# A change to a kernel

A Trainium2 kernel in Tile. Each change is traced through the code before it is run; then its result is given, and at the end why.

## The inputs

From the reference program:

~~~python
D_MODEL = 1024
BATCH = 1
SEQ = 512
DEPTH = 2
N_MIXERS = 2
N_HEADS = 16
HEAD_DIM = D_MODEL // N_HEADS
Q_BLOCK = 128
SSM_GROUP = 16
N_GROUPS = D_MODEL // SSM_GROUP
STATE = 64
D_FF = ((8 * D_MODEL // 3 + 127) // 128) * 128
CONV_W = 3
N_ATTN = (DEPTH + 1) // 2
N_SSM = DEPTH // 2
EPS = 1e-6
DT_MIN = 1e-3
DT_MAX = 1e-1
kernel_name = "hybrid_stickbreak_s5_convffn_adaln"
_drawn_inputs = setup_inputs
def setup_inputs(seed: int = 0) -> dict:
    key = jax.random.key(seed)
    ks = iter(jax.random.split(key, 40))
    nrm = lambda shape, std: jax.random.normal(next(ks), shape, jnp.float32) * std
    D, G, P, H, F = D_MODEL, N_GROUPS, STATE, SSM_GROUP, D_FF
    n_idx = jnp.arange(P, dtype=jnp.float32)
    inp = {}
    inp["x"] = nrm((BATCH, SEQ, D), 1.0)
    inp["c"] = nrm((BATCH, D), 1.0)
    inp["norm_mix"] = 1.0 + nrm((DEPTH, D), 0.02)
    inp["norm_ffn"] = 1.0 + nrm((DEPTH, D), 0.02)
    inp["w_mod"] = nrm((DEPTH, D, 6 * D), 0.5 * D ** -0.5)
    inp["b_mod"] = nrm((DEPTH, 6 * D), 0.02)
    inp["w_qkv"] = nrm((N_ATTN, D, 3 * D), D ** -0.5)
    inp["w_o_attn"] = nrm((N_ATTN, D, D), D ** -0.5)
    inp["w_in_ssm"] = nrm((N_SSM, D, D), D ** -0.5)
    inp["a_re"] = -0.5 + nrm((N_SSM, G, P), 0.01)
    inp["a_im"] = math.pi * n_idx + nrm((N_SSM, G, P), 0.01)
    inp["log_dt"] = jax.random.uniform(next(ks), (N_SSM, G), jnp.float32,
                                       math.log(DT_MIN), math.log(DT_MAX))
    inp["b_re"] = nrm((N_SSM, G, P, H), (2 * H) ** -0.5)
    inp["b_im"] = nrm((N_SSM, G, P, H), (2 * H) ** -0.5)
    inp["c_re"] = nrm((N_SSM, G, H, P), (2 * P) ** -0.5 * 4.0)
    inp["c_im"] = nrm((N_SSM, G, H, P), (2 * P) ** -0.5 * 4.0)
    inp["d_skip"] = nrm((N_SSM, D), 1.0)
    inp["w_glu"] = nrm((N_SSM, D, D), D ** -0.5)
    inp["b_glu"] = nrm((N_SSM, D), 0.02)
    inp["w_o_ssm"] = nrm((N_SSM, D, D), D ** -0.5)
    inp["w_up"] = nrm((DEPTH, D, 2 * F), D ** -0.5)
    inp["conv_w"] = nrm((DEPTH, CONV_W, 2 * F), CONV_W ** -0.5)
    inp["conv_b"] = nrm((DEPTH, 2 * F), 0.02)
    inp["w_down"] = nrm((DEPTH, F, D), F ** -0.5)
    inp["norm_out"] = 1.0 + nrm((D,), 0.02)
    inp["w_fin"] = nrm((D, 2 * D), 0.5 * D ** -0.5)
    inp["b_fin"] = nrm((2 * D,), 0.02)
    return inp
def setup_inputs(seed=0):
    import zlib
    import numpy as np
    out = dict(_drawn_inputs(seed))
    spreads = {}
    factors = {'norm_mix': 8.0,
     'norm_ffn': 7.087,
     'a_re': 64.0,
     'b_im': 2.688,
     'c_im': 2.677,
     'b_glu': 64.0,
     'conv_b': 7.45,
     'norm_out': 8.333,
     'b_re': 2.978,
     'c_re': 2.949,
     'b_fin': 2.902}
    for name, (base, spread) in spreads.items():
        noise = np.random.default_rng([zlib.crc32(name.encode()), seed]).standard_normal(out[name].shape)
        drawn = base * np.exp(spread * noise) if base else spread * noise
        out[name] = __import__('jax').numpy.asarray(drawn.astype(out[name].dtype))
    for name, factor in factors.items():
        out[name] = (out[name] * factor).astype(out[name].dtype)
    return out
~~~

## The kernel

This version passes the check below. Parts that the changes do not touch are left out, as marked.

~~~python
import math
from contextlib import ExitStack, contextmanager
import concourse.bass as bass
import concourse.tile as tile
from concourse import mybir
F32 = mybir.dt.float32
F32R = mybir.dt.float32r
BF16 = mybir.dt.bfloat16
I32 = mybir.dt.int32
AF = mybir.ActivationFunctionType
ALU = mybir.AluOpType
PSUM = bass.MemoryType.PSUM
DRAM = bass.MemoryType.DRAM
P = 128
T = 512
D = 1024
KD = D // P
F = 2816
NF = F // P
NH = 16
HD = 64
NG = 64
NPAIR = NG // 2
GROUPS = (8, 8, 6)
CH = 8
NC = T // CH
EPS = 1e-6
# ... lines 28 to 40 stand in the diff
APIN = 7
FILL = (4, 7, 10, 14)
FILL0 = (8, 10, 12, 14)
FILL7 = (6, 9, 12, 15)
TST = (0, 2, 3)
FINK = 5
FINV = 1
FINA = 8
FINS = 8
FINT = 1
FINL = 1
FORD = (0, 1, 2, 3, 4, 5, 6, 7)
# ... lines 53 to 59 stand in the diff
TAIL = 3
# ... lines 61 to 67 stand in the diff
_COLS = [("c0", KD), ("norm_mix", 2 * KD), ("norm_ffn", 2 * KD), ("b_mod", 96), ("norm_out", KD),
         ("b_fin", 16), ("b_glu", KD), ("conv_w", 2 * 3 * 2 * NF), ("conv_b", 2 * 2 * NF),
         ("d_skip", KD), ("log_dt", NPAIR), ("a_re", NPAIR), ("a_im", NPAIR)]
_OFF = {}
_n = 0
for _k, _w in _COLS:
    _OFF[_k] = _n
# ... lines 75 to 81 left out
def _trunk(ctx, tc, I, out, tap):
    nc = tc.nc
    V, S, G, PE, SP = nc.vector, nc.scalar, nc.gpsimd, nc.tensor, nc.sync
# ... lines 85 to 91 left out
    mm = pool("mm", 6, space=PSUM)
    aux = pool("aux", 2, space=PSUM)
    dram = pool("dram", space=DRAM)
    def bank(p=None, name="ps"):
        p = p or mm
        return p.tile([P, 512], F32, tag="b", name=name)
# ... lines 98 to 104 left out
    SP.dma_start(crow, I["c"])
    for k in range(KD):
        SP.dma_start(x[k], I["xT"][k * P:(k + 1) * P, :])
# ... lines 108 to 118 left out
    pin = {"head": []}
    line = {}
    def follow(eng, fn):
        with tc.issue_after(line[eng].ins) if eng in line else ExitStack():
            line[eng] = fn()
        return line[eng]
    def load_w(src, n=D, name="w", own=None, lined=False):
        raw = wp.tile([P, D], F32, tag="wraw", bufs=3, name=name + "_r")
        if own:
            wh, wl = (own.tile([P, D], F32R, tag=name + g, name=name + g) for g in ("_h", "_l"))
        else:
            wh = wp.tile([P, D], F32R, tag="wH", bufs=NW, name=name + "_h")
            wl = wp.tile([P, D], F32R, tag="wL", bufs=NW, name=name + "_l")
        pin["load"] = SP.dma_start(raw[:, :n], src)
        order = follow if lined else lambda eng, fn: fn()
        order("S", lambda: S.activation(wh[:, :n], raw[:, :n], AF.Copy))
        pin["split"] = order("V", lambda: V.tensor_tensor(wl[:, :n], raw[:, :n], wh[:, :n].bitcast(F32), ALU.subtract))
        return wh, wl
    def mm3(ps, lhs, rhs, start, stop, pinned=False):
        (ah, al), (bh, bl) = lhs, rhs
        ins = PE.matmul(ps, ah, bh, start=start, stop=False)
        if pinned:
            tc.keep_in_program_order(ins)
        PE.matmul(ps, ah, bl, start=False, stop=False)
        PE.matmul(ps, al, bh, start=False, stop=stop)
    def head_w(srcs, nm):
        hx = ExitStack()
        own = hx.enter_context(tc.tile_pool(name=f"hw{nm}", bufs=1, side="right", reuse_waits="tile"))
        return hx, [load_w(src, name=f"{nm}{q}", own=own if q < 2 else None) for q, src in enumerate(srcs)]
    def wk(w, k):
        return w[0][:, k * P:(k + 1) * P], w[1][:, k * P:(k + 1) * P]
    raw = cp.tile([P, 112], F32, tag="modraw", name="modraw")
    mod = cp.tile([P, 112], F32, tag="mod", name="mod")
    G.memset(raw, 0.0)
    def gemv_step(col, pinned=True, w=None, load=True, lined=False):
        if w is None:
            w = gvp.tile([P, D], F32, tag="wg", bufs=2, name=f"wg{col}")
        if load:
            SP.dma_start(w, I["w_modT"][col * P:(col + 1) * P, :])
        mul = lambda: V.scalar_tensor_tensor(w, w, 1.0, cact, ALU.mult, ALU.mult, accum_out=raw[:, col:col + 1])
        ins = follow("V", mul) if lined else mul()
# ... lines 160 to 164 left out
    def mcol(l, v, j):
        return l * 48 + v * 8 + j
    bgq = []
    for l, v in [(0, 2), (0, 3), (0, 4), (0, 5)] + [(1, v) for v in range(6)] + [(2, 0), (2, 1)]:
        for j in range(KD):
            bgq.append((mcol(l, v, j), None))
        bgq.append((None, mcol(l, v, 0)))
    def bg(n, pinned=True, lined=False):
        while n > 0 and bgq:
            c, f = bgq.pop(0)
            if c is None:
                gemv_fin(f)
            else:
                gemv_step(c, pinned, lined=lined)
                n -= 1
        if bgq and bgq[0][0] is None:
            gemv_fin(bgq.pop(0)[1])
# ... lines 182 to 185 left out
    HALF = (slice(0, T // 2), slice(T // 2, T))
    FULL = slice(0, T)
    def new_acc():
        return np_.tile([P, T], F32, tag="acc", bufs=1, name="acc")
    def acc_sq(acc, k, cr=FULL):
        if k == 0:
            S.activation(acc[:, cr], x[0][:, cr], AF.Square)
        else:
            sq = np_.tile([P, T], F32, tag="sq", bufs=2, name="sq")
            S.activation(sq[:, cr], x[k][:, cr], AF.Square)
            V.tensor_tensor(acc[:, cr], acc[:, cr], sq[:, cr], ALU.add)
    def rstd_new(acc):
        return dict(acc=acc, ps=bank(aux, "stat"), dg=np_.tile([P, T], F32, tag="dg", bufs=1, name="dg"), bc={})
# ... lines 199 to 203 left out
    def rstd_y(R, cr, pinned=False, more=(), between=lambda: None):
        t0, t1 = cr.start // P, cr.stop // P
        ps = R["ps"]
        parts = [R["acc"]] + list(more)
        for q, part in enumerate(parts):
            if q:
                between()
            for i in range(t0, t1):
                ins = PE.matmul(ps[:, i:i + 1], part[:, i * P:(i + 1) * P], ones[:, 0:1], start=q == 0 and (i == t0 or len(parts) == 1), stop=q == len(parts) - 1 and (i == t1 - 1 or q == 0))
# ... lines 213 to 220 left out
        V.scalar_tensor_tensor(y, t, 1.5, y, ALU.add, ALU.mult)
        return y
    def rstd_stat(R, cr, pinned=False):
        t0, t1 = cr.start // P, cr.stop // P
        dg = R["dg"]
        y = rstd_y(R, cr, pinned)
        for i in range(t0, t1):
# ... lines 228 to 234 stand in the diff
        R["bc"][cr.start] = bc
    def new_h():
        hh = [hp_.tile([P, T], F32R, tag=f"hH{k}", name=f"hH{k}") for k in range(KD)]
        hl = [hp_.tile([P, T], F32R, tag=f"hL{k}", name=f"hL{k}") for k in range(KD)]
        return hh, hl
    def half_cols(ap, cr):
        return ap.rearrange("p (j c) -> p j c", j=CH)[:, :, cr.start // CH:cr.stop // CH]
    def norm_tile(h, k, bc, a, b, cr=FULL, pinned=False, first=None, mid=None):
# ... lines 243 to 249 stand in the diff
        keep(pin["nt"])
        if first:
            first()
        act = S.activation(hh, t, AF.Identity, bias=b[:, k:k + 1], scale=a[:, k:k + 1])
        keep(act)
        aff = S.activation(u, t, AF.Identity, bias=b[:, k:k + 1], scale=a[:, k:k + 1])
        keep(aff)
        if mid:
            mid()
        dve = V.tensor_tensor(hl, u, hf, ALU.subtract)
        keep(dve)
# ... lines 261 to 275 stand in the diff
            for ins in pin["head"][-1] if pins is None else pins:
                st.enter_context(tc.issue_after(ins.ins))
            yield
    def resid(mt, ps, gate, cr, acc2, perm, lined=False):
        xs, pv = x[mt][:, cr], ps[:, cr]
        if perm:
            xs = xs.rearrange("p (c j) -> p j c", j=CH)
            pv = half_cols(ps, cr)
        add = lambda: V.scalar_tensor_tensor(xs, pv, gate, xs, ALU.mult, ALU.add)
        follow("V", add) if lined else add()
        if acc2 is not None:
            acc_sq(acc2, mt, cr)
    def out_proj(wsrc, rhs, gcol, acc2, nm, tail=TAIL, perm=False, n=D, after=lambda: None, part=(), last=None, head=None, getw=None, step=lambda: None):
        nk = len(rhs)
        whole = KD - (tail if acc2 is not None else 0)
        lined = getw is not None
        getw = getw or (lambda mt: load_w(wsrc(mt), n=n, name=f"{nm}{mt}"))
        def cols(ap, cr):
            return half_cols(ap, cr) if perm and cr != FULL else ap[:, cr]
        def run(ps, w, cr, mid={}, k0=0, pinned=False):
            for k in range(k0, nk):
                if k in mid:
                    mid[k]()
                mm3(cols(ps, cr), wk(w, k), (cols(rhs[k][0], cr), cols(rhs[k][1], cr)), k == 0, k == nk - 1, k in mid or pinned)
        def gate(mt):
            return mod[:, gcol + mt:gcol + mt + 1]
        part = list(part)
        if not part:
            for mt in range(NHOLD):
                w, ps = getw(mt), bank(name=f"{nm}{mt}")
                for k in range(nk - 1):
                    mm3(ps, wk(w, k), rhs[k], k == 0, False, True)
                part.append((w, ps, nk - 1))
        for mt in range(whole):
            if mt < len(part):
                w, ps, k0 = part[mt]
            else:
                w, ps, k0 = getw(mt), bank(name=f"{nm}{mt}"), 0
            run(ps, w, FULL, k0=k0, pinned=mt < len(part))
            step()
            resid(mt, ps, gate(mt), FULL, acc2, perm, lined)
            after()
        ws = [(mt, getw(mt), bank(name=f"{nm}{mt}")) for mt in range(whole, KD)]
        if acc2 is None:
            return None
        if head:
            pin["hw"] = head_w(*head)
        sqrt_table()
        R = rstd_new(acc2)
        ca, cb = HALF
        for mt, w, ps in ws:
            run(ps, w, ca, pinned=True)
            resid(mt, ps, gate(mt), ca, acc2, perm)
        for q, (mt, w, ps) in enumerate(ws):
# ... lines 330 to 332 left out
            if q == 2:
                mid[MIDK if nk > 6 else MIDN] = lambda: rstd_bc(R, ca, aux, True)
            run(ps, w, cb, mid, pinned=True)
# ... lines 336 to 338 left out
            else:
                resid(mt, ps, gate(mt), cb, acc2, perm)
        return R
    def up_src(l, i, s):
        r = (l * 2 * NF + 2 * i + s) * P
        return I["w_up"][r:r + P, :]
    def ffn(l, R, prep=None, last=None, hook=lambda: None):
        b = mod[:, mcol(l, 3, 0):mcol(l, 3, 0) + KD]
        a = scale_of("norm_ffn", l, mcol(l, 4, 0))
        h = new_h()
# ... lines 349 to 356 stand in the diff
                todo += [(up_src(l, i, s), D, f"up{l}_{i}_{s}") for i in range(max(i0, 2), i0 + gn) for s in range(2)]
                todo += [(I["w_down"][(l * KD + mt) * P:(l * KD + mt + 1) * P, i0 * P:(i0 + gn) * P], gn * P, f"dn{l}_{gi}_{mt}") for mt in range(KD)]
                i0 += gn
            made = []
            def split_next(lined=True):
                if todo:
                    src, n, nm = todo.pop(0)
                    made.append(load_w(src, n=n, name=nm, lined=lined))
            def take():
                if not made:
                    split_next(False)
                return made.pop(0)
            def conv(i, s, ps):
# ... lines 370 to 374 left out
                follow("S", lambda: S.activation(ca, ps, AF.Identity, bias=small[:, cb:cb + 1], scale=tapw[2]))
                for q in (1, 2):
                    follow("V", lambda: V.scalar_tensor_tensor(ca[:, q:], ps[:, :T - q], tapw[2 - q], ca[:, q:], ALU.mult, ALU.add))
                return ca
            def unit_out(i, j, pss, nxt=lambda: None):
                cg = conv(i, 0, pss[0])
                nxt()
                follow("S", lambda: S.activation(cg, cg, AF.Silu))
                cv = conv(i, 1, pss[1])
                m = fp.tile([P, T], F32, tag="gm", bufs=1, name="gm")
                follow("V", lambda: V.tensor_tensor(m, cg, cv, ALU.mult))
# ... lines 386 to 388 left out
                follow("S", lambda: S.activation(gh, m, AF.Copy))
                follow("V", lambda: V.tensor_tensor(gl, m, gh.bitcast(F32), ALU.subtract))
                return gh, gl
            i0 = 0
            step = None
            credit = [0.0]
            def pace(us):
                credit[0] += us
                while credit[0] >= PACE:
                    credit[0] -= PACE
                    step()
            line.clear()
            for gi, gn in enumerate(GROUPS):
                gs = []
                i = i0
# ... lines 404 to 418 stand in the diff
                    pin["prep"] = [pin["split"]]
                    for q in range(2):
                        gs.append(unit_out(q, q, [hd[2 * q + s][3] for s in range(2)]))
                    i = 2
                    step = prep(fc) if prep else (lambda: None)
                for i in range(i, i0 + gn):
                    av = []
                    for s in range(2):
                        w, ps = take(), bank(name=f"up{l}_{i}_{s}")
                        for k in range(KD):
# ... lines 429 to 435 stand in the diff
                    if l == 0 and gi < 2:
                        bg(1, lined=True)
                    pace(5.4)
                head = None
                if gi == 2 and prep:
                    while step():
                        pass
                    head = [I["w_in"][bi * P:(bi + 1) * P, :] for bi in range(4)], "win"
                R2 = out_proj(lambda mt: I["w_down"][(l * KD + mt) * P:(l * KD + mt + 1) * P, i0 * P:(i0 + gn) * P], gs, mcol(l, 5, 0),
                         acc2 if gi == 2 else None, f"dn{l}_{gi}_", tail=TAIL + (FINT if last else 0), n=gn * P, after=after, last=last if gi == 2 else None, head=head,
                         getw=lambda mt: take(), step=split_next)
                i0 += gn
            while step():
                pass
        return R2
    def attention(acc, late):
        with ExitStack() as ac:
            ap = ac.enter_context(tc.tile_pool(name="attn", bufs=1, reuse_waits="tile"))
            wgs = ap.tile([P, 4, D], F32, tag="vn", name="wgs")
            def wload(v, k):
                c = mcol(0, v, k)
                pe_pin(SP.dma_start(wgs[:, (2 * k + 1 - v) % 4, :], I["w_modT"][c * P:(c + 1) * P, :]))
            wload(1, 0)
            SP.dma_start(consts, I["consts"])
            SP.dma_start(small[:, :NMOD], I["small"][:, :NMOD])
            wload(0, 0)
            a = cp.tile([P, KD], F32, tag="Amix0", name="Amix0")
            def loads(k):
# ... lines 464 to 466 left out
                pin["load"] = SP.dma_start(raw, I["w_v"][k * P:(k + 1) * P, :])
                pe_pin(pin["load"])
                return raw
            def high(k):
                w = [wp.tile([P, D], F32R, tag=f"w{g.upper()}", bufs=NW, name=f"wv{k}_{g}") for g in "hl"]
                pe_pin(S.activation(w[0], raws[k], AF.Copy))
                return w
            def gv(v, k):
                gemv_step(mcol(0, v, k), True, wgs[:, (2 * k + 1 - v) % 4, :], False)
                c = mcol(0, v, k)
# ... lines 477 to 479 left out
            def gain(k):
                wn = sm("norm_mix", k, 1)
                pe_pin(S.activation(a[:, k:k + 1], mod[:, mcol(0, 1, k):mcol(0, 1, k) + 1], AF.Identity, bias=wn, scale=wn))
            def prods(k, w):
                for i in vo:
                    nb, tt = divmod(i, 4)
                    mm3(vb[i], (h[0][k][:, tt * P:(tt + 1) * P], h[1][k][:, tt * P:(tt + 1) * P]),
                        (w[0][:, nb * 512:(nb + 1) * 512], w[1][:, nb * 512:(nb + 1) * 512]), k == 0, k == KD - 1, k == 0)
            R = rstd_new(acc)
            R["bc"] = {0: bank(aux, "rbc"), T // 2: bank(name="rbc")}
            rb = np_.tile([P, T], F32, tag="sq", bufs=2, name="rb")
            gv(1, 0)
            spare = bank(name="spare")
# ... lines 493 to 496 left out
            y = rstd_y(R, FULL, True, late)
# ... lines 498 to 500 left out
            for cr in HALF:
                pe_pin(PE.matmul(R["bc"][cr.start][:, cr], ones, R["dg"][:, cr], start=True, stop=True))
            idle(NIDLE[2])
            raw0 = wp.tile([P, D], F32, tag="wraw", bufs=3, name="wv0_r")
            pe_pin(SP.dma_start(raw0, I["w_v"][0:P, :]))
# ... lines 506 to 519 left out
            for n, i in enumerate(vo):
                vb[i] = bank(mm if n < 6 else aux, f"v{i}")
            raws = {1: loads(1)}
            SP.dma_start(small[:, NMOD:], I["small"][:, NMOD:])
            raws[2] = loads(2)
            for q, cr in enumerate(HALF):
                norm_tile(h, 0, R["bc"][cr.start], a, mod[:, 0:KD], cr, pinned=True, mid=lambda: low0(q))
            for cr in HALF:
                pe_pin(S.activation(rb[:, cr], R["bc"][cr.start][:, cr], AF.Copy))
# ... lines 529 to 531 left out
            for k in range(1, KD):
# ... lines 533 to 542 left out
                norm_tile(h, k, rb, a, mod[:, 0:KD], FULL, True, first, mid)
                prods(k, w)
                w = nxt[0]
            last_load = pin["load"]
            G.memset(maskb[:, :T - P], 0.0)
            G.tensor_scalar(maskb[:, T - P:], maskf, -1.0, 1.0, ALU.mult, ALU.add)
# ... lines 549 to 558 left out
            for b in range(2):
                for h2 in range(2):
                    G.memset(kz[b][h2][(1 - h2) * HD:(2 - h2) * HD].bitcast(F32), 0.0)
            with behind_head([last_load]):
                SP.dma_start(sV[0:1, :].rearrange("o (a b) -> (o a) b", a=16), kz[0][0][HD:HD + 16, :D // 16].bitcast(F32))
            vs = [ap.tile([P, 512], F32, tag=f"o{i}", name=f"vs{i}") for i in range(8)]
            for i in range(8):
                nb, tt = divmod(i, 4)
                SP.dma_start(sV[1 + tt * P:1 + (tt + 1) * P, nb * 512:(nb + 1) * 512], vn[:, tt, nb * 512:(nb + 1) * 512])
            for i in range(8):
                nb, tt = divmod(i, 4)
                SP.dma_start(vs[i], sV[tt * P:(tt + 1) * P, nb * 512:(nb + 1) * 512])
# ... lines 571 to 578 left out
            def proj(pr):
                units, r = [], [None, None]
                qk[pr] = r
                def unit(s, w, ps, k):
                    mm3(ps, wk(w, k), (h[0][k], h[1][k]), k == 0, k == KD - 1)
# ... lines 584 to 591 left out
                    for h2, (t, own, other) in enumerate(((st[0], lo, hi), (st[1], hi, lo))):
                        S.activation(t[own], ps[own], AF.Copy)
                        if s:
                            if DUP == "d":
                                SP.dma_start(t[other], t[own])
                            elif DUP == "s":
                                S.activation(t[other], ps[own], AF.Copy)
                            else:
                                (V if DUP == "v" else G).tensor_copy(t[other], t[own])
# ... lines 601 to 604 left out
                for nm in QK:
                    s = "qk".index(nm)
                    w = load_w(I["w_qk"][(2 * pr + s) * P:(2 * pr + s + 1) * P, :], name=f"w{nm}{pr}")
                    ps = bank(name=f"{nm}{pr}")
                    units += [lambda s=s, w=w, ps=ps, k=k: unit(s, w, ps, k) for k in range(KD)]
                return units
            def z_row(pr, i):
                qs, ks = qk[pr]
                if i == 0:
                    wts[pr] = [[None] * 4 for _ in range(2)]
# ... lines 615 to 617 left out
                for h2 in range(2):
                    z = bank(mm if (i, h2) in ZM else aux, f"z{pr}_{i}_{h2}")
# ... lines 620 to 622 left out
                    zs.append(z)
                for h2 in range(2):
                    om = ap.tile([P, T], F32, tag="om", bufs=OMB, name="om")
                    S.activation(om[:, :n], zs[h2][:, :n], AF.Sigmoid, scale=-scale)
                    pin["scan"] = V.tensor_tensor_scan(om[:, :n][:, ::-1], om[:, :n][:, ::-1], maskb[:, T - n:][:, ::-1], 1.0, ALU.mult, ALU.max)
                    wts[pr][h2][i] = om
            wT = {}
            def t_grp(pr, gi):
                js = ((0,), (1,), (2, 3))[gi]
                for h2 in range(2):
                    pt = bank(aux if pr >= TAUX else mm, name=f"t{pr}_{h2}_{gi}")
# ... lines 634 to 642 left out
                    wT[pr, h2, gi] = t
            po = {}
            def av(pr, js):
                if 0 in js:
                    po[pr] = bank(name=f"o{pr}")
                for j in js:
                    for h2 in range(2):
                        src = wT[pr, h2, min(j, 2)]
                        src = src[:, 256:384] if j == 3 else src[:, :T - j * P]
                        hd = (2 * pr + h2) * HD
                        ins = PE.matmul(po[pr][h2 * HD:(h2 + 1) * HD, j * P:], vn[:, j, hd:hd + HD], src, start=j == 0, stop=j == 3)
                        if pr >= APIN:
                            pe_pin(ins)
                if 3 in js and pr >= 6:
                    S.activation(oh[pr], po[pr], AF.Copy)
                    V.tensor_tensor(ol[pr], po[pr], oh[pr].bitcast(F32), ALU.subtract)
# ... lines 659 to 663 left out
            def window(pr, units, fill=FILL):
                n, done = len(units), 0
                pv = pr - 1
                for st, share in enumerate(fill):
                    want = -(-n * share // 16)
                    for u in units[done:want]:
                        u()
                    done = max(done, want)
                    if pv >= 0:
                        if st == TST[0]:
                            t_grp(pv, 0)
                            t_grp(pv, 1)
                        if st == TST[1]:
                            av(pv, (0, 1))
                            t_grp(pv, 2)
                        if st == TST[2]:
                            av(pv, (2, 3))
                    if pr < 8 and st < 4:
                        z_row(pr, st)
                for u in units[done:]:
                    u()
            def wsrc(mt):
                return I["w_oa"][mt * P:(mt + 1) * P, :]
            for u in proj(0):
                u()
            part = []
            for pr in range(7):
                units = proj(pr + 1)
                if pr == 6:
                    part = [[load_w(wsrc(mt), name=f"wo{mt}"), None] for mt in range(2)]
                window(pr, units, FILL if pr else FILL0)
                if pr < 5:
                    with behind_head([last_load]):
                        bg(BGA)
            oh, ol = new_h()
            def wo_unit(mt, k):
                if not k:
                    part[mt][1] = bank(name=f"wo{mt}")
                if k not in have:
                    have.add(k)
                    S.activation(oh[k], oT[k], AF.Copy)
                    V.tensor_tensor(ol[k], oT[k], oh[k].bitcast(F32), ALU.subtract)
                mm3(part[mt][1], wk(part[mt][0], k), (oh[k], ol[k]), k == 0, False, APIN < 8)
            have = {6, 7}
            def wo_units(ks, mts):
# ... lines 709 to 720 stand in the diff
    sT = dram.tile([8, P, 8, P], F32, tag="sT", name="sT")
    sR = dram.tile([8, P, 2, 256], F32, tag="sR", name="sR")
    sL = dram.tile([2, 8, NPAIR * P], F32, tag="sL", name="sL")
    decay = cp.tile([P, NPAIR], F32, tag="decay", name="decay")
    def ssm_prep(fc):
        pp = fc.enter_context(tc.tile_pool(name="prep", bufs=1, reuse_waits="tile"))
        E = G
        def cmul(orr, oi, ar, ai, br, bi, t1, t2, e=E):
# ... lines 729 to 736 left out
        def gen():
# ... lines 738 to 741 left out
            pt_ = tc1.enter_context(tc.tile_pool(name="prept", bufs=1, reuse_waits="tile"))
            def v32(tag, n=NPAIR, dt=F32):
                return pt_.tile([P, n], dt, tag=tag, name=tag)
            def expo(dst, src):
# ... lines 746 to 748 left out
                V.tensor_scalar(xx, src, -87.0, 88.0, ALU.max, ALU.min)
# ... lines 750 to 783 left out
            for q in range(4):
                for ri, u in enumerate((co, si)):
                    V.tensor_tensor(pw[:, ri, 1 << q, :], mag, u[:, q, :], ALU.mult)
# ... lines 787 to 790 left out
            for n, base in ((1, 2), (3, 4)):
                m0, m1 = (pw[:, ri, base:base + 1, :].to_broadcast([P, n, NPAIR]) for ri in range(2))
# ... lines 793 to 815 left out
            def lf_out():
                pt = bank(aux, "ptl")
# ... lines 818 to 821 left out
                SP.dma_start(sL.rearrange("r (s a) (q n) -> (a q) (r s) n", s=2, n=P), lt)
            HP = NPAIR // 2
            for hb in range(2):
                ps_ = slice(hb * HP, (hb + 1) * HP)
                tb = pt_.tile([P, 2, HP, NC], F32, tag="tb", name="tb")
                tt = pt_.tile([P, 2, HP, 32], F32, tag="tt", name="tt")
                E.memset(tb[:, 0, :, 0:1], 1.0)
                E.memset(tb[:, 1, :, 0:1], 0.0)
                for q in range(6):
                    n = 1 << q
                    e0, e1 = bcast(co[:, 3 + q, ps_], n), bcast(si[:, 3 + q, ps_], n)
                    cmul(tb[:, 0, :, n:2 * n], tb[:, 1, :, n:2 * n], tb[:, 0, :, :n], tb[:, 1, :, :n], e0, e1, tt[:, 0, :, :n], tt[:, 1, :, :n])
                    if q > 3:
                        yield
# ... lines 836 to 842 stand in the diff
            kza = pb.tile([P, 2, 112 + P], F32, tag="kz", name="kz")
            bda = pb.tile([P, 2, 2, 4, 32], F32, tag="bd", name="bd")
            E.memset(kza[:, :, :112], 0.0)
            E.memset(bda, 0.0)
            t1 = pb.tile([P, 4 * 144], F32, tag="t1", name="t1")
            t2 = pb.tile([P, 4 * 144], F32, tag="t2", name="t2")
            bb = pb.tile([P, 2, NPAIR, 16], F32, tag="bb", name="bb")
            ball = pb.tile([P, 2, NPAIR, 16], F32, tag="bl", name="ball")
            for ri in range(2):
                SP.dma_start(ball[:, ri].rearrange("p a b -> p (a b)"), I[("b_re", "b_im")[ri]])
# ... lines 853 to 855 left out
            def direct(bi, bd, cl):
                pk = bank(aux, f"pk{bi}")
                for ri in range(2):
                    for q in range(4):
                        pe_pin(PE.matmul(pk[q * 32:(q + 1) * 32, :P], bd[:, ri, q, :], cl[:, ri, q, 0:8, :].rearrange("p a h -> p (a h)"), start=ri == 0, stop=ri == 1))
# ... lines 861 to 863 left out
                for j in range(8):
                    SP.dma_start(sT[bi].rearrange("(h j) g c -> j g h c", j=8)[j], kz[:, 112 - 16 * j:240 - 16 * j])
            def held(out, in_):
                tc.keep_in_program_order(SP.dma_start(out, in_))
            def load_bl(bi):
# ... lines 869 to 871 left out
                for ri in range(2):
                    held(lam[:, ri, :], sL[ri, :, cs].rearrange("(o j) x -> o j x", o=1).to_broadcast([16, 8, 512]))
                    held(bt[:, ri, :], I[("b_reT", "b_imT")[ri]][:, cs].rearrange("h (o x) -> h o x", o=1).to_broadcast([16, 8, 512]))
                return lam, bt
            def cl_out(bi, cl):
                for ri in range(2):
                    for g2 in range(2):
                        held(sC[bi, ri * 64:ri * 64 + 64].rearrange("n (q g) c -> g n q c", g=2)[g2],
                             cl[g2 * 64:g2 * 64 + 64, ri, :, 1:, :].rearrange("n q a h -> n q (a h)"))
            owe = None
            nxt = load_bl(0)
            for bi in range(8):
# ... lines 884 to 886 left out
                bc = pb.tile([P, 2, 4, 16], F32, tag="bc", name="bc")
                for ri in range(2):
                    held(bc[:, ri].rearrange("p a b -> p (a b)"), I[("c_re", "c_im")[ri]][:, bi * 64:(bi + 1) * 64])
# ... lines 890 to 893 left out
                held(sB[bi].rearrange("p r n -> p (r n)"), bl.rearrange("p r n -> p (r n)"))
# ... lines 895 to 904 left out
                def cv(ri):
                    return bc[:, ri].rearrange("p q (o h) -> p q o h", o=1).to_broadcast([P, 4, 9, 16])
# ... lines 907 to 920 left out
            tc2.close()
        g = gen()
        def step():
            try:
                with behind_head(), behind_head(pin["prep"]):
# ... lines 926 to 932 left out
    def ssm(R):
        b = mod[:, mcol(1, 0, 0):mcol(1, 0, 0) + KD]
        a = scale_of("norm_mix", 1, mcol(1, 1, 0))
        h = new_h()
        with ExitStack() as zc:
            zp = zc.enter_context(tc.tile_pool(name="ssz", bufs=1, reuse_waits="tile"))
            zf = [zp.tile([P, T], F32, tag=f"z{k}", name=f"z{k}") for k in range(KD)]
            blk = [dict() for _ in range(8)]
            with ExitStack() as sc:
                tp = sc.enter_context(tc.tile_pool(name="sst", bufs=1, reuse_waits="tile"))
                def load_scan(bi):
# ... lines 944 to 957 stand in the diff
                    load_out(bi)
                hx, ws = pin["hw"]
                hd = [(ws[bi], bank(name=f"u{bi}")) for bi in range(4)]
                head_mm(R, h, a, b, hd)
                hx.close()
                sp = sc.enter_context(tc.tile_pool(name="ssm", bufs=1, reuse_waits="tile"))
                dense = []
                def run(n):
                    for q in range(min(n, len(dense))):
                        dense.pop(0)()
                def mm(*q, **kw):
                    pe_pin(PE.matmul(*q, **kw))
                def u_out(bi, ps):
# ... lines 971 to 975 left out
                    pin["u"] = SP.dma_start(u.rearrange("p g c -> p (g c)"), sU[bi].rearrange("j (h g) c -> h j (g c)", g=8))
                for bi in range(4):
                    u_out(bi, hd[bi][1])
                u_loads = pin["u"]
                bg(2)
# ... lines 981 to 985 left out
                def st_scan(bi):
# ... lines 987 to 990 left out
                    pv = bank(aux, name=f"pv{bi}")
                    for q in range(4):
                        for ri in range(2):
                            for g2 in range(2):
                                mm(pv[g2 * 64:g2 * 64 + 64, ri * 256 + q * 64:ri * 256 + q * 64 + 64],
                                   d["B"][:, ri, q * P + g2 * 64:q * P + g2 * 64 + 64], u[:, 2 * q + g2, :], start=True, stop=True)
# ... lines 997 to 1005 left out
                    for ri in range(2):
                        V.tensor_tensor(m1[:, ri], m1[:, ri], m2[:, ri], (ALU.add, ALU.subtract)[ri])
                        V.tensor_tensor_scan(vr[:, ri], rho, m1[:, ri], 0.0, ALU.mult, ALU.add)
# ... lines 1009 to 1011 left out
                    for ri in range(2):
                        pin["comb"] = V.tensor_tensor(s1[:, ri], s1[:, ri], s2[:, ri], (ALU.subtract, ALU.add)[ri])
                    st = d["st"] = sts[bi % 2]
                    for ri in range(2):
                        for g2 in range(2):
                            S.activation(st[ri * 64:ri * 64 + 64].rearrange("p (q g) c -> p q g c", g=2)[:, :, g2, 1:],
                                         s1[g2 * 64:g2 * 64 + 64, ri].rearrange("p (q c) -> p q c", q=4)[:, :, :NC - 1], AF.Copy)
                def st_out(bi):
                    d = blk[bi]
                    u, st = d["u"], d["st"]
                    py = bank(aux, name=f"py{bi}")
                    for src, tab in ((u, "T"), (st, "C")):
                        for q in range(4):
                            for g2 in range(2):
                                mm(py[g2 * 64:g2 * 64 + 64, q * P:(q + 1) * P], src[:, 2 * q + g2, :], d[tab][:, 2 * q + g2, :],
                                   start=tab == "T" and q == 0, stop=tab == "C" and q == 3)
# ... lines 1028 to 1038 left out
                def u_units(bi):
                    with behind_head(pin["head"][HEADW[bi - 4]]):
                        w = load_w(I["w_in"][bi * P:(bi + 1) * P, :], name=f"win{bi}")
                    ps = bank(name=f"u{bi}")
                    def unit(k):
                        mm3(ps, wk(w, k), (h[0][k], h[1][k]), k == 0, k == KD - 1, True)
# ... lines 1045 to 1047 left out
                def glu_units(k):
                    with behind_head([u_loads]):
                        w = load_w(I["w_gluk"][k * P:(k + 1) * P, :], n=NGLU * P, name=f"wglk{k}")
                    S.activation(zh[0][k], zf[k], AF.Copy)
                    V.tensor_tensor(zh[1][k], zf[k], zh[0][k].bitcast(F32), ALU.subtract)
                    dense.extend(lambda mt=mt: mm3(gb[mt], wk(w, mt), (zh[0][k], zh[1][k]), k == 0, k == KD - 1, True) for mt in range(NGLU))
                def glu_w(mt):
                    return load_w(I["w_glu"][(mt - NGLU) * P:(mt - NGLU + 1) * P, :], name=f"wgl{mt}")
                u_units(4)
                u_units(5)
                run(UPRE)
# ... lines 1059 to 1061 left out
                run(USTG[0])
                st_scan(1)
                u_units(7)
                run(USTG[1])
                pz = bank(name="pz")
                gb = None
                for s_ in range(2, 10):
# ... lines 1069 to 1087 stand in the diff
                    mm3(g5, wk(gw, k), (zh[0][k], zh[1][k]), k == 0, False, True)
                glu_units(KD - 1)
                run(100)
                mm3(g5, wk(gw, KD - 1), (zh[0][KD - 1], zh[1][KD - 1]), False, True, True)
                gb.append(g5)
            gp = zc.enter_context(tc.tile_pool(name="ssg", bufs=1, reuse_waits="tile"))
            gz = []
            for mt in range(KD):
                if mt < len(gb):
                    ps = gb[mt]
                else:
                    w = glu_w(mt)
                    ps = bank(name=f"glu{mt}")
                    for k in range(KD):
                        mm3(ps, wk(w, k), (zh[0][k], zh[1][k]), k == 0, k == KD - 1)
                sg = gp.tile([P, T], F32, tag="sg", bufs=2, name="sgl")
                S.activation(sg, ps, AF.Sigmoid, bias=sm("b_glu", mt, 1))
                V.tensor_tensor(sg, sg, zf[mt], ALU.mult)
                gh = gp.tile([P, T], F32R, tag=f"gzH{mt}", name=f"gzH{mt}")
                gl = gp.tile([P, T], F32R, tag=f"gzL{mt}", name=f"gzL{mt}")
# ... lines 1108 to 1113 stand in the diff
        return R
    acc = new_acc()
    S.activation(crow, crow, AF.Silu)
    sqrt_table()
    pc = [bank(name=f"pc{q}") for q in range(2)]
    for q in range(2):
        pe_pin(PE.matmul(pc[q], ones[0:1, :], crow[:, q * 512:(q + 1) * 512], start=True, stop=True))
    late = []
    for k in range(KD):
        sq = acc if k == 0 else np_.tile([P, T], F32, tag=("sq", "nt1")[k % 2], bufs=2, name="sq")
        S.activation(sq, x[k], AF.Square)
        if k >= NACC:
            late.append(sq)
# ... lines 1127 to 1132 left out
    R = attention(acc, late)
    for k in range(KD):
        tap(f"x1_{k}", x[k])
    R = ffn(0, R, prep=ssm_prep)
    for k in range(KD):
        tap(f"x2_{k}", x[k])
    R = ssm(R)
    for k in range(KD):
        tap(f"x3_{k}", x[k])
    b = mod[:, mcol(2, 0, 0):mcol(2, 0, 0) + KD]
# ... lines 1143 to 1145 left out
    with ExitStack() as fctx:
        F_ = {}
        def hook():
            bg(1000)
            gctx.close()
            op = F_["op"] = fctx.enter_context(tc.tile_pool(name="fin", bufs=1, side="right", reuse_waits="tile"))
            F_["a"] = scale_of("norm_out", 0, mcol(2, 1, 0))
            sF = dram.tile([D], F32, tag="sF", name="sF")
            SP.dma_start(sF.rearrange("(k p) -> p k", p=P), b)
            F_["brow"] = op.tile([P, D], F32, tag="brow", name="brow")
            SP.dma_start(F_["brow"], sF.rearrange("(o d) -> o d", o=1).to_broadcast([P, D]))
        ca, cb = HALF
        def last(R):
            op, a, brow = F_["op"], F_["a"], F_["brow"]
            bcs = op.tile([P, H], F32, tag="bcs", name="bcs")
            bci = S.activation(bcs, R["bc"][0][:, ca], AF.Copy)
# ... lines 1162 to 1164 left out
            for k in range(KD - 1):
                G.tensor_scalar(xa[k], x[k][:, cb], a[:, k:k + 1], 0.0, ALU.mult, ALU.add)
            S.activation(xa[KD - 1], x[KD - 1][:, cb], AF.Copy, scale=a[:, KD - 1:KD])
            pt = [bank(name=f"fin{q}") for q in range(4)]
# ... lines 1169 to 1175 left out
            for q, k in enumerate(FORD):
                t = op.tile([P, H], F32, tag="t", bufs=4, name="ft")
                with behind_head([sqi] if k else [bci]), behind_head([R["nsd"]]) if q >= FINA else ExitStack():
                    if k < FINV:
                        V.tensor_tensor(t, x[k][:, ca], R["bc"][0][:, ca], ALU.mult)
                    else:
                        G.tensor_tensor(t, x[k][:, ca], bcs, ALU.mult)
                    if q < FINS:
                        S.activation(o2[k // 2][:, k % 2, :], t, AF.Identity, bias=b[:, k:k + 1], scale=a[:, k:k + 1])
                    else:
                        G.tensor_scalar(o2[k // 2][:, k % 2, :], t, a[:, k:k + 1], b[:, k:k + 1], ALU.mult, ALU.add)
                if FORD.index(k ^ 1) < q:
                    SP.dma_start(out_t[(k & 6) * P:((k & 6) + 2) * P, :].rearrange("(k p) t -> p k t", p=P), o2[k // 2])
            n = D // FINC
            for q in [(1, n - 1)] + [(tt, c) for tt in range(2) for c in range(n) if (tt, c) != (1, n - 1)]:
                tt, c = q
                cs = slice(c * FINC, (c + 1) * FINC)
                src = pt[2 * tt + c * FINC // 512][:, c * FINC % 512:c * FINC % 512 + FINC]
                o = op.tile([P, FINC], F32, tag="on", bufs=2 * n, name="fn")
                if q == (1, n - 1) and FINL:
                    S.activation(o, src, AF.Copy, scale=y[:, tt:tt + 1])
                    G.tensor_tensor(o, o, brow[:, cs], ALU.add)
                else:
                    V.scalar_tensor_tensor(o, src, y[:, tt:tt + 1], brow[:, cs], ALU.mult, ALU.add)
                SP.dma_start(out_n[tt * P:(tt + 1) * P, cs], o)
        ffn(1, R, last=last, hook=hook)
def _layout(i):
# ... lines 1203 to 1236 left out
    up = [pack(i["w_up"][l]).reshape(2, NF, P, D).transpose(1, 0, 2, 3).reshape(2 * F, D) for l in range(2)]
    glu = i["w_glu"][0][perm][:, perm]
    a = {
        "xT": i["x"][0].T,
        "c": i["c"],
        "small": np.concatenate([small[k] for k, _ in _COLS], axis=1),
# ... lines 1243 to 1251 left out
        "w_up": np.concatenate(up, axis=0),
# ... lines 1253 to 1276 left out
~~~

## The check

Each version is built for the chip and then run in the instruction-level simulator with its race detector on. The run must end, and the outputs must be finite and agree with the reference within bounds. A version can fail by a data race, a semaphore race, a deadlock, NaN or inf, wrong values, a read of memory that it has not written, or a refusal by the build. The simulator fills memory that was never written with NaN and refuses most reads of bytes that still belong to an earlier tile. Tile gives a tile its slot at its first write; tiles of one tag take their slots in the order in which the code first writes them, while other ready work may be reordered; a deadlock over slots is found when the kernel is built.

## Change 1, to the kernel above

~~~diff
--- before.py
+++ after.py
@@ -28,13 +28,14 @@
 NW = 5
 MIDK = 1
 STATK = 0
-HEADK = 5
+HEADK = 6
+HEADS = (1, 2)
 HEADB = (3, 2)
-HEADW = (4, 7, 10, 12)
-UPRE = 10
+HEADW = (4, 8, 11, 13)
+UPRE = 12
 NACC = 6
 NIDLE = (7, 4, 4)
-USTG = (7, 8)
+USTG = (6, 7)
 BGU = 2
 PACE = 12.0
 NHOLD = 2
@@ -53,7 +54,7 @@
 FINC = 512
 NGLU = 5
 NU = 4
-NPRE = 4
+NPRE = 3
 KPRE = 5
 NWT = 4
 MIDN = 2
@@ -61,7 +62,6 @@
 DUP = 's'
 QK = 'kq'
 BGA = 5
-BGW = 1
 ZM = ((1, 0), (1, 1), (3, 0), (3, 1))
 OMB = 9
 TAUX = 7
@@ -228,7 +228,7 @@
             ins = V.tensor_scalar(dg[:, i * P:(i + 1) * P], ident, y[:, i - t0:i - t0 + 1], None, ALU.mult)
         return ins
     def rstd_bc(R, cr, pl, pinned=False):
-        bc = R["bc"].get(0) or bank(pl, "rbc")
+        bc = bank(pl, "rbc")
         ins = PE.matmul(bc[:, cr], ones, R["dg"][:, cr], start=True, stop=True)
         if pinned:
             pe_pin(ins)
@@ -243,7 +243,9 @@
         n = cr.stop - cr.start
         t = np_.tile([P, T], F32, tag="nt1", bufs=2, name="nt1")[:, :n]
         u = np_.tile([P, T], F32, tag="nt2", bufs=1, name="nt2")[:, :n]
-        pin["nt"] = V.tensor_tensor(t, x[k][:, cr], bc[:, cr], ALU.mult)
+        for part in HALF if cr == FULL and isinstance(bc, dict) else (cr,):
+            src = bc[part.start] if isinstance(bc, dict) else bc
+            pin["nt"] = V.tensor_tensor(t[:, part.start - cr.start:part.stop - cr.start], x[k][:, part], src[:, part], ALU.mult)
         hh, hl = h[0][k][:, cr], h[1][k][:, cr]
         hf = hh.bitcast(F32)
         keep = pe_pin if pinned else lambda ins: None
@@ -261,15 +263,18 @@
         pin["head"].append([act, aff, dve])
     def head_mm(R, h, a, b, hd):
         pin["head"] = []
-        for cr in HALF + (FULL,):
-            for k in range(HEADK) if cr != FULL else range(HEADK, KD):
-                if cr.start == 0 and k == 2:
+        todo = [(k, HALF[0]) for k in range(HEADK)] + [(k, HALF[1]) for k in range(HEADK)] + [(k, FULL) for k in range(HEADK, KD)]
+        made = 0
+        for n, (k, cr) in enumerate(todo):
+            while made < (min(n + 3, HEADK) if cr == HALF[0] else n + 1):
+                norm_tile(h, todo[made][0], R["bc"], a, b, todo[made][1])
+                made += 1
+            for q, (w, ps) in enumerate(hd):
+                if cr == HALF[0] and (k, q) == HEADS:
                     rstd_stat(R, HALF[1], True)
-                norm_tile(h, k, R["bc"][0], a, b, cr)
-                for q, (w, ps) in enumerate(hd):
-                    if cr == HALF[0] and (k, q) == HEADB:
-                        rstd_bc(R, HALF[1], None, True)
-                    mm3(ps[:, cr], wk(w, k), (h[0][k][:, cr], h[1][k][:, cr]), k == 0 and cr.start == 0, k == KD - 1)
+                if cr == HALF[0] and (k, q) == HEADB:
+                    rstd_bc(R, HALF[1], mm, True)
+                mm3(ps[:, cr], wk(w, k), (h[0][k][:, cr], h[1][k][:, cr]), k == 0 and cr.start == 0, k == KD - 1)
     @contextmanager
     def behind_head(pins=None):
         with ExitStack() as st:
@@ -349,8 +354,6 @@
         acc2 = new_acc()
         with ExitStack() as fc:
             fp = fc.enter_context(tc.tile_pool(name=f"ffn{l}", bufs=1, reuse_waits="tile"))
-            def up_w(i, s):
-                return load_w(up_src(l, i, s), name=f"up{l}_{i}_{s}"), bank(name=f"up{l}_{i}_{s}")
             todo = []
             i0 = 0
             for gi, gn in enumerate(GROUPS):
@@ -404,15 +407,10 @@
                 if gi == 2:
                     hook()
                 if gi == 0:
-                    if l:
-                        hx, ws = pin["hw"]
-                        hd = [(q, s, ws[2 * q + s], bank(name=f"up{l}_{q}_{s}")) for q in range(2) for s in range(2)]
-                    else:
-                        hx = None
-                        hd = [(q, s) + up_w(q, s) for q in range(2) for s in range(2)]
+                    hx, ws = pin["hw"]
+                    hd = [(q, s, ws[2 * q + s], bank(name=f"up{l}_{q}_{s}")) for q in range(2) for s in range(2)]
                     head_mm(R, h, a, b, [q[2:] for q in hd])
-                    if hx:
-                        hx.close()
+                    hx.close()
                     for q in range(4):
                         with behind_head(pin["head"][HEADW[q]]):
                             split_next(False)
@@ -429,7 +427,7 @@
                             mm3(ps, wk(w, k), (h[0][k], h[1][k]), k == 0, k == KD - 1)
                         av.append(ps)
                     gs.append(unit_out(i, i - i0, av, split_next))
-                    if l or i - i0 < (0, 3, 4)[gi]:
+                    if l or i - i0 < (8, 0, 3)[gi]:
                         bg(BGU if l else 1, lined=True)
                     pace(11.0)
                 def after():
@@ -709,12 +707,12 @@
                 return [lambda mt=mt, k=k: wo_unit(mt, k) for k in ks for mt in mts]
             part.append([load_w(wsrc(2), name="wo2"), None])
             window(7, wo_units(range(KPRE), range(3)), FILL7)
-            part.append([load_w(wsrc(3), name="wo3"), None])
             with behind_head([pin["scan"]]):
                 bg(6, False)
-            window(8, wo_units(range(KPRE), (3,)) + wo_units(range(KPRE, 7), range(4)))
-            acc2 = new_acc()
-            R = out_proj(wsrc, list(zip(oh, ol)), mcol(0, 2, 0), acc2, "wo", part=[(w, ps, 7) for w, ps in part], after=lambda: bg(BGW))
+            window(8, wo_units(range(KPRE, 7), range(3)))
+        acc2 = new_acc()
+        R = out_proj(wsrc, list(zip(oh, ol)), mcol(0, 2, 0), acc2, "wo", part=[(w, ps, 7) for w, ps in part],
+                     head=([up_src(0, q, s) for q in range(2) for s in range(2)], "upo"))
         return R
     sB = dram.tile([8, P, 2, 512], F32, tag="sB", name="sB")
     sC = dram.tile([8, P, 8, P], F32, tag="sC", name="sC")
@@ -836,7 +834,7 @@
                     if hb == 0 and q == 4:
                         lf_out()
                 for ri in range(2):
-                    SP.dma_start(sR[hb * 4:(hb + 1) * 4, :, ri, :].rearrange("b p n -> p b n"), tb[:, ri].rearrange("p (b q) c -> p b (q c)", b=4))
+                    G.dma_start(sR[hb * 4:(hb + 1) * 4, :, ri, :].rearrange("b p n -> p b n"), tb[:, ri].rearrange("p (b q) c -> p b (q c)", b=4))
             tc1.close()
             tc2 = ExitStack()
             pb = tc2.enter_context(tc.tile_pool(name="prepb", bufs=1, reuse_waits="tile"))
@@ -944,14 +942,14 @@
                     d = blk[bi]
                     d["B"] = tp.tile([P, 2, 512], F32, tag="pB", bufs=2, name="pB")
                     d["R"] = tp.tile([P, 2, 256], F32, tag="pR", bufs=2, name="pR")
-                    SP.dma_start(d["B"].rearrange("p r n -> p (r n)"), sB[bi].rearrange("p r n -> p (r n)"))
-                    SP.dma_start(d["R"].rearrange("p r n -> p (r n)"), sR[bi].rearrange("p r n -> p (r n)"))
+                    for g, src in (("B", sB), ("R", sR)):
+                        follow("P", lambda: SP.dma_start(d[g].rearrange("p r n -> p (r n)"), src[bi].rearrange("p r n -> p (r n)")))
                 def load_out(bi):
                     d = blk[bi]
                     d["T"] = tp.tile([P, 8, P], F32, tag="pT", bufs=2, name="pT")
                     d["C"] = tp.tile([P, 8, P], F32, tag="pC", bufs=2, name="pC")
-                    SP.dma_start(d["T"].rearrange("p r n -> p (r n)"), sT[bi].rearrange("p r n -> p (r n)"))
-                    SP.dma_start(d["C"].rearrange("p r n -> p (r n)"), sC[bi].rearrange("p r n -> p (r n)"))
+                    for g, src in (("T", sT), ("C", sC)):
+                        follow("P", lambda: SP.dma_start(d[g].rearrange("p r n -> p (r n)"), src[bi].rearrange("p r n -> p (r n)")))
                 for bi in range(2):
                     load_scan(bi)
                 for bi in range(2):
@@ -1069,19 +1067,20 @@
                     st_out(s_ - 2)
                     if s_ < 8:
                         st_scan(s_)
-                        load_out(s_)
                     if s_ + 1 < 8:
                         load_scan(s_ + 1)
+                    if s_ < 8:
+                        load_out(s_)
                     if s_ > 2:
                         if s_ == 3:
                             zh = new_h()
                             gb = [bank(name=f"glu{mt}") for mt in range(NGLU)]
                         glu_units(s_ - 3)
-                    run(1)
+                    run(2)
                     st_tr(s_ - 2)
                     if s_ >= 8:
                         with behind_head([pin["comb"]]):
-                            bg(12 - s_, False)
+                            bg(3, False)
                     run(100)
                 gw, g5 = glu_w(NGLU), bank(aux, name=f"glu{NGLU}")
                 for k in range(KD - 1):
@@ -1108,6 +1107,8 @@
                 S.activation(gh, sg, AF.Copy)
                 V.tensor_tensor(gl, sg, gh.bitcast(F32), ALU.subtract)
                 gz.append((gh, gl))
+                if mt >= len(gb):
+                    bg(2)
             acc2 = new_acc()
             R = out_proj(lambda mt: I["w_os"][mt * P:(mt + 1) * P, :], gz, mcol(1, 2, 0), acc2, "wos", perm=True, after=lambda: bg(min(1, sum(q[0] is not None for q in bgq) - 24)),
                          head=([up_src(1, q, s) for q in range(2) for s in range(2)], "uph"))
~~~

### Trace

1. Hunks in order.
- Constants: `HEADK` 5→6, new `HEADS`, `HEADW` up to 13, `UPRE`/`USTG`, `NPRE` 4→3, `BGW` removed.
- `rstd_bc`: always a fresh bank.
- `norm_tile`: `bc` may be a dict of two banks, so a FULL tile takes two V multiplies into tag `nt1`.
- `head_mm`: one `todo` list, norms up to three ahead, second `rbc` in pool `mm`.
- `ffn`: `up_w` gone; layer 0 also takes `pin["hw"]`; bg counts (0,3,4)→(8,0,3).
- `attention`: `wo3` prefetch gone; `out_proj` moved outside `ac`, with `head=(…, "upo")`, no `after`.
- `ssm_prep`: the `sR` store moves from SP to G.
- `ssm`: table loads chained by `follow("P", …)`, `load_scan` before `load_out`, `run(2)`, `bg(3, False)`, `bg(2)` in the GLU tail.

2. `head_mm` indices. `todo` holds 6 + 6 + 2 = 14 entries. n=0: `made` goes to min(3,6)=3. n=3: min(6,6)=6. n=6 (k=0, HALF[1]): to 7. n=12: to 13, n=13: to 14. Each entry's norm precedes its matmuls, and `pin["head"]` gains 14 lists, so `HEADW` = 13 is the last valid index.

3. Is `R["bc"][256]` present when first read? `rstd_stat` for HALF[1] runs at (1,2) and `rstd_bc(R, HALF[1], mm, True)` at (3,2), both while cr is HALF[0], n ≤ 3. The first HALF[1] norm is at n=6. `rstd_bc` ends with `R["bc"][cr.start] = bc`. Key 0 comes from `out_proj`'s `rstd_bc(R, ca, aux, True)`. Closed.

4. Columns of the two banks. Each bank receives only `bc[:, cr]`, half its columns. `norm_tile` reads `src[:, part]` with `src = bc[part.start]`: bank 0 columns 0–255, bank 256 columns 256–511. For FULL, `t[:, 0:256]` and `t[:, 256:512]` are both filled. For HALF[1], `t[:, 0:256]`. Attention passes a tile, not a dict, and takes `(cr,)`. One PSUM input per V instruction, legal by the Trainium skill's PSUM page.

5. Written bits in `hd`. The start is only at `k == 0 and cr.start == 0`. That first matmul clears the whole bank's bits and sets columns 0–255; HALF[1] k=0 runs with start False onto clear bits and overwrites; k=6,7 FULL find bits set everywhere and add. The page on PSUM states this rule for `first_mm`. No other start lands in those banks, as `rbc` has its own.

6. PSUM slots. `aux` (2): `stat` and the HALF[0] `rbc`. `mm` (6): four `hd` plus the new `rbc` is five. The three tail banks of the preceding `out_proj` are freed by residuals earlier in program order. In ssm, `u4` takes the sixth and `u5` one already freed; later `pz` plus five `glu` banks fill all six, after `rbc`'s last reader, the k=7 norm. No wait points at later code.

7. Lookahead buffers. `nt1` has two slots and `nt2` one; tiles are written and released in code order. The pinned `rstd_stat` at (1,2) needs only the second half of `acc`, from `out_proj`. Norms emitted ahead of it need only bank 0. No cycle.

8. Attention. Units before: window 7 does k 0–4 for mt 0–2; window 8 has 6 units, k 5 and 6 × mt 0–2, thresholds 2, 3, 4, 6. k=5 copies `oT[5]` inside `ac`; `oh[6]` comes from `av(6)` in window 7 and `oh[7]` from `av(7)` in window 8. `out_proj` resumes at k0=7 for three parts, then loads mt 3 and 4 itself. Does it read the closed `ap` pool? `oh`, `ol` are from `hp_`, weights from `wp`, banks from `mm`; none is in `ap`.

9. Head weights for layer 0. `up_src` is defined in `_trunk` before the call. `head_w` places q 0,1 in its own pool (four 4 KiB tiles, 16 KiB) and q 2,3 in `wp`. Tail 3 + 2 = 5 = `NW`. In `ffn(0)`, `pin["hw"]` is read at gi=0, before `win` overwrites it at gi=2; `uph` follows in ssm. `todo` starts at unit 2, so the four head weights are not loaded twice. Space: `ap` is closed first, and layer 1 already holds a head pool beside `ffn1`. `prep` opens after `hx.close()`. A full sum cannot be formed, and nothing points to a larger peak.

10. The modulation queue is the delicate part: a late column would be read unwritten. Attention: 5 × 5 + 6 = 31, so (0,2), (0,3), (0,4) are finished and (0,5) lacks one. Earlier `bg(BGW)` supplied it. Who reads (0,5)? Only `ffn(0)`'s `out_proj` gate. gi=0 units i=2..7 satisfy i−0 < 8, giving 6: total 37, and the 32nd triggers its `gemv_fin`. Closed before the first residual.

11. Continuing: gi=0 `after` 8 → 45; gi=1 units 0, `after` 8 → 53; gi=2 three units → 56. ssm needs (1,0) at 40 and (1,1) at 48: done. (1,2) at 56: done. ssm: `bg(2)` 58, s_=8 and 9 give 64, GLU mt 6,7 (`len(gb)` is 6) give 68. `out_proj` `after`: remaining 28, 27, 26, 25 give one each, then min(1,0)=0: 72. `ffn(1)` reads (1,3) and (1,4), finished at exactly 72, and the trailing `if bgq and bgq[0][0] is None` pops the fin. (1,5) at 80: six units × `BGU` reach 84 before gi=0's gate. The units of gi=1 drain the rest before the hook.

12. `G.dma_start` for `sR`: SBUF to DRAM, same dtype F32, runs of 256 elements, about 512 per transfer; a plain DMA from the Pool queue is legal by the skill's DMA page. `tb` is written by G operations before; its next memset at hb=1 must wait for the store, a dependence of Tile. The reader, `load_scan`, reads the same DRAM tile, tracked likewise.

13. `follow("P", …)`: the lambdas run at once, so `g` and `src` are current. Chain order is code order. `load_scan(s_+1)` needs the `pB` slot of block s_−1, read by an earlier `st_scan`; `load_out(s_)` needs block s_−2's `pT`, read by `st_out(s_ - 2)` above it. No link waits for later code. `load_scan(2)` would be in lines left out. `line.clear()` in `ffn(1)` removes the key.

14. Dense counts: 12 + 6 + 7 = 25, equal to 10 + 7 + 8. The remainder empties in `run(100)` at s_=2, before `zh = new_h()` at s_=3 and before `st_scan(4)`. `run(2)` only moves work earlier. `glu_units(s_ - 3)` uses a `zf` finished one trip before. No reader of `NPRE` is printed.

15. Weighing: the riskiest access is the (0,5) gate in `ffn(0)`, closed by `(8, 0, 3)[gi]`; next is the mm `rbc`, closed by the five-of-six count. No fault was found; the remaining doubt is unseen space and `NPRE`. The forecast is a pass.

Verdict before the run: it passes the check (chance of passing: 84 in 100).

### Result

The version passed the check.

## Why change 1 passed

A near version read memory that it had not written, or went out of bounds:

~~~text
RuntimeError: Attempt to read data for sbuf tensor mod_108 (id: 22) accessed memory that's uninitialized
~~~

From that version to this one:

~~~diff
--- before.py
+++ after.py
@@ -1109,5 +1109,5 @@
                 gz.append((gh, gl))
                 if mt >= len(gb):
-                    bg(1)
+                    bg(2)
             acc2 = new_acc()
             R = out_proj(lambda mt: I["w_os"][mt * P:(mt + 1) * P, :], gz, mcol(1, 2, 0), acc2, "wos", perm=True, after=lambda: bg(min(1, sum(q[0] is not None for q in bgq) - 24)),
~~~

It holds because the change moves background modulation columns from attention into later code and still has enough of them done when `ffn(1)` starts. The queue `bgq` is in order, and `mod` gets a group only when its `gemv_fin` runs, after the group's eighth column.

`ffn(1)` begins by slicing `mod` for (1,3), which its norms read as the bias, and by reading it, through `scale_of("norm_ffn", l, mcol(l, 4, 0))`, for (1,4). The second ends at column 72.

The printed calls give 31 in attention, 25 in `ffn(0)` (6 + 8 + 0 + 8 + 3), 2 early in `ssm`, 6 from `bg(3, False)` at `s_` 8 and 9, and 4 from `bg(2)` at `mt` 6 and 7: 68. In the five calls of `out_proj`'s `after`, remainders 28, 27, 26, 25 yield one column each and 24 yields none: 72, exactly the need. The idle fifth call could make up one missing column, but not two.

With `bg(1)` the total is 66. Remainders 30 to 26 yield five columns, so 71, and the (1,4) group is not finished. The message names an uninitialized read of `mod_108`; the reader is likely that `scale_of`, which the message does not name. That the read needs the earlier write comes from the code; refusing it is the checker's rule.

On a chip. No chip run of this version is shown, and a pass in the simulator leaves that open.

The trace in hindsight. Step 11 decided it: its sums 56, 58, 64, 68 and 72 all recount, as does "finished at exactly 72", and the near version fails one column short, which fits. Step 15 put the (0,5) gate first, but that one has slack: 37 columns against 32 before the first residual, while (1,4) is met exactly, with one call of `after` idle. Before the change the count was also 68 ahead of `after`: 36 from attention, 23 from `ffn(0)`, 2, then 4 and 3. The result settles the doubts about space and `NPRE` for the build and simulator only. Steps 9 and 13 rested partly on sums or lines not printed.

To carry over. When a change shifts steps of an in-order background queue between phases, add up the steps finished before each consumer, including caps such as `min(1, ...)` and the number of calls, and check that the group's finishing step is reached.
